# A change to a kernel

A Trainium2 kernel in raw Bass. Each change is traced through the code before it is run; then its result is given, and at the end why.

## The inputs

From the reference program:

~~~python
D_MODEL = 1024
BATCH = 1
SEQ = 256
DEPTH = 1
D_MIX = D_MODEL
D_ATT = D_MIX // 2
ATT_HEAD_DIM = 64
ATT_HEADS = D_ATT // ATT_HEAD_DIM
D_MLSTM = D_MIX - D_ATT
MLSTM_HEADS = 4
MLSTM_HEAD_DIM = D_MLSTM // MLSTM_HEADS
IN_WIDTH = 3 * D_ATT + 4 * D_MLSTM + 2 * MLSTM_HEADS
MOBA_BLOCK = 256
MOBA_TOPK = 3
MOBA_Q_CHUNK = 32
ROPE_THETA = 10000.0
MLSTM_CHUNK = 128
CONV_WIDTH = 4
N_GROUPS = 4
EXPERTS_PER_GROUP = 8
N_EXPERTS = N_GROUPS * EXPERTS_PER_GROUP
TOP_K_EXPERTS = 2
D_EXPERT = 512
MOE_BLOCK_ROWS = 256
NORM_EPS = 1e-6
NEG_INF = -1e30
DEPTH_2 = 2
N_MEM = 256
EPS = 1e-6
SEQ_WIDTH = 2 * D_MODEL
XA_HEADS = 4
XA_HEAD_DIM = D_MODEL // XA_HEADS
XA_WIDTH = XA_HEADS * XA_HEAD_DIM
MIX_WIDTH = SEQ_WIDTH + XA_WIDTH
GLA_HEADS = 4
GLA_DK = (D_MODEL // 2) // GLA_HEADS
GLA_DV = SEQ_WIDTH // GLA_HEADS
GLA_RANK = 16
GLA_TAU = 16.0
GLA_CHUNK = 64
S5_GROUP = 16
S5_GROUPS = SEQ_WIDTH // S5_GROUP
S5_STATE = 64
S5_CHUNK = 128
S5_DT_MIN = 1e-3
S5_DT_MAX = 1e-1
def setup_inputs(seed=0):
    out = dict(first_inputs(seed))
    for name, value in second_inputs(seed + 1).items():
        if name != "x":
            out[name + "_2"] = value
    return out
def setup_inputs(seed=0):
    import zlib
    import numpy as np
    out = dict(_drawn_inputs(seed))
    spreads = {}
    factors = {'norm1_g': 5.428,
     'conv_b': 8.0,
     'attn_out_g': 7.101,
     'mlstm_out_g': 8.0,
     'norm2_g': 3.912,
     'b_rg': 8.0,
     'b_re': 7.808,
     'norm_w_2': 3.109,
     'mem_norm_w_2': 8.0,
     'gla_gate_bias_2': 2.916,
     'gla_out_norm_w_2': 6.811,
     's5_lam_re_2': 200.0,
     's5_b_glu_2': 64.0,
     'final_norm_w_2': 22.489,
     's5_lam_im_2': 25.304,
     's5_log_step_2': 27.68,
     's5_b_re_2': 35.664,
     's5_b_im_2': 35.544,
     's5_c_re_2': 35.08,
     's5_c_im_2': 35.136}
    for name, (base, spread) in spreads.items():
        noise = np.random.default_rng([zlib.crc32(name.encode()), seed]).standard_normal(out[name].shape)
        drawn = base * np.exp(spread * noise) if base else spread * noise
        out[name] = jnp.asarray(drawn.astype(out[name].dtype))
    for name, factor in factors.items():
        out[name] = (out[name] * factor).astype(out[name].dtype)
    return out
~~~

## The kernel

This version passes the check below. Parts that the changes do not touch are left out, as marked.

~~~python
from contextlib import ExitStack
import numpy as np
import concourse.bass as bass
from concourse import mybir
F32 = mybir.dt.float32
I32 = mybir.dt.int32
U32 = mybir.dt.uint32
ALU = mybir.AluOpType
ACT = mybir.ActivationFunctionType
AX = mybir.AxisListType.X
P = 128
TOK = 256
TT = TOK // P
D = 1024
# ... lines 15 to 20 stand in the diff
TWO_PI = 2.0 * np.pi
TWO_PI_A = 6.28125
TWO_PI_B = float(np.float32(int((TWO_PI - TWO_PI_A) * 2 ** 21) / 2 ** 21))
TWO_PI_C = float(np.float32(TWO_PI - TWO_PI_A - TWO_PI_B))
ROUND = 12582912.0
N_ADA, N_IN, N_OUT, N_EXP = 12, 7, 2, 32
# ... lines 27 to 34 stand in the diff
T_S5_OUT = T_GLU + 8
# ... lines 36 to 44 stand in the diff
COLS = {}
_at = 0
for _name, _n in (("c", 8), ("b_ada", 32), ("norm1_g", 8), ("norm2_g", 8), ("conv_w", 32), ("conv_b", 8),
# ... lines 48 to 50 left out
N_COLS = _at
ROWS = {}
_at = 0
for _name, _n in (("b_g1", 1024), ("b_g2", 1024), ("attn_out_g", 512), ("mlstm_out_g", 512), ("norm_f_g", 1024),
                  ("b_router", 36), ("gla_bias", 512), ("gla_out_g", 512), ("final_norm", 1024)):
# ... lines 56 to 58 left out
class Core:
    def __init__(self, nc, ctx, dram):
        self.nc, self.ctx, self.dram = nc, ctx, dram
        self.ring = self.sb("ring", [P, RING, TILE])
        self.const = self.sb("const", [P, N_CONST])
        self.cols = self.sb("cols", [P, N_COLS])
        self.rows = self.sb("rows", [P, N_ROWS])
        self.x = self.sb("x", [P, TT, D])
        self.hT = self.sb("hT", [P, KD, TOK])
# ... lines 68 to 72 left out
        self.ps = ctx.enter_context(nc.psum_tensor("ps", [P, 8, 512], F32))
        self.stage_sems = None
        self.landed = [self.sem(f"weights_landed_{j}") for j in range(RING)]
        self.tile_done = self.sem("tile_done")
        self.stage_sems = []
    def sb(self, name, shape, dt=F32, ctx=None):
        return (ctx or self.ctx).enter_context(self.nc.sbuf_tensor(name, shape, dt))
    def sem(self, name):
        if self.stage_sems is None:
            return self.ctx.enter_context(self.nc.semaphore(name))
        self.stage_sems.append(self.nc.alloc_semaphore(name))
        return self.stage_sems[-1]
# ... lines 85 to 88 left out
    def c(self, name):
        a, b = CONSTS[name]
        return self.const[:, a:b]
# ... lines 92 to 99 left out
    def wait_tile(self, pe, n):
        pe.wait_ge(self.landed[n % RING], 16 * (n // RING + 1))
def bc(ap, axis, n):
    ap = ap.unsqueeze(axis)
    shape = list(ap.shape)
# ... lines 105 to 112 stand in the diff
    body = (n1 - n0) // RING
    if body > 1:
        with sp.Fori(0, body) as i:
            for j in range(RING):
                sp.wait_ge(k.tile_done, i * RING + (n0 + j - (RING - 1)))
                sp.dma_start(k.ring[:, (n0 + j) % RING, :],
                             k.dram["weights"][bass.ds(i * RING + (n0 + j), 1)].rearrange("a p n -> (a p) n")
                             ).then_inc(k.landed[(n0 + j) % RING], 16)
# ... lines 121 to 123 left out
def tm_tile(k, pe, n, lhs, out, k0=0):
# ... lines 125 to 127 left out
        for kk in range(KD):
            last = pe.matmul(out[:, t, :], lhs[:, k0 + kk, t * P:(t + 1) * P], w[:, kk, :],
                             start=(kk == 0), stop=(kk == KD - 1))
    last.then_inc(k.tile_done, 1)
def fm_tile(k, pe, n, rhs, out, k0=0):
# ... lines 133 to 135 left out
        for kk in range(KD):
            last = pe.matmul(out[:, f, :], w[:, kk, f * P:(f + 1) * P], rhs[:, k0 + kk, :],
                             start=(kk == 0), stop=(kk == KD - 1))
    last.then_inc(k.tile_done, 1)
# ... lines 140 to 144 left out
class NormT:
    def __init__(self, k, name, x, ctx, xn):
# ... lines 147 to 149 left out
        self.summed = k.sem(f"{name}_squares_summed")
        self.rstd_ready = k.sem(f"{name}_rstd_ready")
        self.scaled = k.sem(f"{name}_scaled")
        self.turned = k.sem(f"{name}_turned")
        self.done = k.sem(f"{name}_done")
    def act(self, act):
        for t in range(TT):
            act.activation(self.xn[:, t, :], self.x[:, t, :], ACT.Square,
                           accum_out=self.ss[:, t:t + 1]).then_inc(self.summed, 1)
    def pool(self, pool):
        pool.wait_ge(self.summed, TT)
        rsqrt_mean(self.k, pool, self.rstd[:], self.ss[:], D).then_inc(self.rstd_ready, 1)
# ... lines 162 to 169 left out
    def dve_out(self, dve, out, scale, shift=None):
        dve.wait_ge(self.turned, KD)
        src = self.k.ps[:, 0:4, :].rearrange("p b (f t) -> p (b f) t", f=2)
        for f in range(KD):
            dve.tensor_scalar(out[:, f, :], src[:, f, :], scale[:, f:f + 1],
                              None if shift is None else shift[:, f:f + 1], ALU.mult,
                              *(() if shift is None else (ALU.add,))).then_inc(self.done, 1)
# ... lines 177 to 180 left out
    return pool.tensor_tensor(out=out, in0=out, in1=k.c("minus_half")[:, 0:n], op=ALU.pow)
# ... lines 182 to 205 left out
def stage_modulation(k):
    nc, d = k.nc, k.dram
    with ExitStack() as ctx:
# ... lines 209 to 222 left out
        small_in, rows_in, x_in, mem_in, pos_in = (k.sem(s) for s in ("small_in", "rows_in", "x_in", "mem_in", "pos_in"))
        cexp_ready, csil_ready, row_out, angles_ready, tables_ready, cols_done = (
            k.sem(s) for s in ("cexp_ready", "csil_ready", "gate_rows_out", "angles_ready", "tables_ready", "cols_done"))
        mod_ps, row_ps = k.ps[:, 6, :], k.ps[:, 4:6, :]
        with nc.Block() as block:
            @block.sync
            def _(sp):
                sp.dma_start(k.cols[:], d["cols"]).then_inc(small_in, 16)
                sp.dma_start(k.const[:], d["consts"]).then_inc(small_in, 16)
                for n in range(RING):
                    sp.dma_start(k.ring[:, n, :], d["weights"][n]).then_inc(k.landed[n], 16)
                sp.dma_start(pos[:], d["positions"]).then_inc(pos_in, 16)
                sp.dma_start(mem[:], d["mem"]).then_inc(mem_in, 16)
                sp.dma_start(k.x[:], d["x"]).then_inc(x_in, 16)
                sp.dma_start(k.rows[:], d["rows"].partition_broadcast(P)).then_inc(rows_in, 16)
                stream(k, sp, T_ADA, T_ADA + N_ADA)
            @block.scalar
            def _(act):
                act.wait_ge(small_in, 32)
                act.activation(cexp[:], k.col("c", 0, KD), ACT.Exp, scale=-1.0).then_inc(cexp_ready, 1)
                act.wait_ge(mem_in, 16)
                norm_m.act(act)
                act.wait_ge(x_in, 16)
                norm_x.act(act)
                act.wait_ge(angles_ready, 2)
                act.activation(k.sin[:], red[:], ACT.Sin).then_inc(tables_ready, 1)
                act.activation(k.cos[:], redc[:], ACT.Sin).then_inc(tables_ready, 1)
            @block.gpsimd
            def _(pool):
                norm_m.pool(pool)
                norm_x.pool(pool)
            @block.vector
            def _(dve):
# ... lines 256 to 263 left out
                dve.sem_inc(row_out, 1)
# ... lines 265 to 268 left out
                    dve.tensor_scalar(ang[:, t, :], k.c("inv_freq"), posf[:, t:t + 1], None, ALU.mult)
# ... lines 270 to 276 left out
                for half, gate in enumerate(("b_g1", "b_g2")):
                    for j in range(2):
                        dve.wait_ge(k.tile_done, 6 * half + 5 + j)
# ... lines 280 to 321 left out
        def _(sp):
            sp.dma_start(a["w_gate"][:], k.dram["w_gate"]).then_inc(wg_in, 16)
            stream(k, sp, T_IN, T_IN + N_IN)
# ... lines 325 to 465 left out
def stage_conv(k, a):
    nc = k.nc
    with ExitStack() as ctx:
        acc = k.sb("conv_acc", [P, KD, TOK], ctx=ctx)
# ... lines 470 to 481 left out
            def _(pool):
                pool.memset(q4[:], 0.0).then_inc(arow, 1)
# ... lines 484 to 556 left out
            def _(pe):
                pe.wait_ge(m_ready, 1)
                pe.wait_ge(e_ready, 1)
                for t in range(TT):
                    last = pe.transpose(k.ps[:, t, 0:P], q4[:, t * P:(t + 1) * P], k.c("ident"))
                last.then_inc(quads_ready, 1)
def stage_mlstm(k, a):
    nc = k.nc
    with ExitStack() as ctx:
# ... lines 566 to 571 left out
        a_bc, masked, d_exp, s_raw, s_ready, kt, kw_ready, c_done, c_out, num0, num1, inter = (
            k.sem(s) for s in ("a_bc", "d_masked", "d_exp", "s_raw", "s_ready", "k_turned", "kw_ready", "c_done", "c_out",
# ... lines 574 to 579 left out
        acc = lambda i, h: k.ps[:, i + h // 2, 256 * (h % 2):256 * (h % 2) + 129]
# ... lines 581 to 609 left out
            def _(act):
                act.wait_ge(masked, 1)
                for h in range(4):
                    for t in range(TT):
                        s = slice(t * P, (t + 1) * P)
                        last = act.activation(dm[:, h, s], dm[:, h, s], ACT.Exp, bias=b_col(h, t))
                last.then_inc(d_exp, 1)
# ... lines 617 to 621 left out
                    last = dve.tensor_tensor(dm[:, :, s], abc[:, :, s], bc(k.c("causal_t"), 1, 4), ALU.add)
# ... lines 623 to 655 left out
def stage_out_projection(k, a):
    nc = k.nc
    with ExitStack() as ctx:
# ... lines 659 to 666 left out
        squares, rstd_ready, sig_exp, mix_ready, mix_turned, mixT_ready, x_ready, logits, router_in = (
            k.sem(s) for s in ("mix_squares", "head_rstd_ready", "sig_exp", "mix_ready", "mix_turned", "mixT_ready",
                               "x_ready", "logits_done", "router_in"))
        tps = k.ps[:, 0:4, :].rearrange("p b (f t) -> p (b f) t", f=2)
        groups = ((0, 512, 64, 0, 8, "attn_out_g"), (512, 1024, 128, 8, 12, "mlstm_out_g"))
        with nc.Block() as block:
# ... lines 673 to 679 stand in the diff
                act.wait_ge(x_ready, 1)
                norm.act(act)
            @block.gpsimd
# ... lines 683 to 688 left out
                    last = pool.tensor_tensor(out=rstd[:, t, :], in0=rstd[:, t, :], in1=k.c("minus_half")[:, 0:12],
                                              op=ALU.pow)
# ... lines 691 to 693 left out
            def _(dve):
# ... lines 695 to 717 left out
                for n in range(N_OUT):
                    dve.wait_ge(k.tile_done, T_OUT + n + 1)
# ... lines 720 to 728 left out
            def _(pe):
# ... lines 730 to 735 left out
                pe.wait_ge(norm.done, KD)
                pe.wait_ge(router_in, 16)
                for t in range(TT):
                    for kk in range(KD):
                        last = pe.matmul(k.ps[:, 4 + t, 0:36], k.hT[:, kk, t * P:(t + 1) * P], w_router[:, kk, :],
# ... lines 741 to 764 stand in the diff
                dve.drain()
                dve.tensor_copy(g8[:, :, 0:4], a["logits"][:, :, 0:4])
                dve.drain()
# ... lines 768 to 770 left out
                for t in range(TT):
                    dve.max_index(gi[:, t, :], gm[:, t, :], g8[:, t, :])
                    dve.tensor_scalar(ge[:, t, :], a["logits"][:, t, 0:4], gm[:, t, 0:1], None, ALU.subtract)
                dve.drain()
# ... lines 775 to 781 stand in the diff
                                      a["logits"][:, t, 4:36].rearrange("p (g e) -> p g e", g=4),
                                      bc(gmask[:, t, :], 2, 8), ALU.mult)
                dve.drain()
                dve.tensor_scalar(gmask[:], gmask[:], -NEG, NEG, ALU.mult, ALU.add)
# ... lines 786 to 790 left out
                for t in range(TT):
                    dve.max(et[:, t, :], em[:, t, :])
                dve.drain()
                for t in range(TT):
                    dve.max_index(ei[:, t, :], et[:, t, :], em[:, t, :])
# ... lines 796 to 801 stand in the diff
                dve.drain()
                dve.tensor_tensor(w1[:], w1[:], gs[:], ALU.mult)
                dve.drain()
                dve.reciprocal(w1[:], w1[:])
                dve.drain()
# ... lines 807 to 878 stand in the diff
        xn = k.sb("xn2", [P, TT, D], ctx=ctx)
        f = NormT(k, "norm_f", k.x, ctx, xn)
        g = NormT(k, "gla_norm", k.x, ctx, xn)
        x_ready, x_normed = k.sem("moe_added"), k.sem("x_normed")
        with nc.Block() as block:
            @block.vector
            def _(dve):
                dve.tensor_tensor(a["moe"][:], a["moe"][:], bc(k.row("b_g2"), 1, TT), ALU.mult)
                dve.drain()
                dve.tensor_tensor(k.x[:], k.x[:], a["moe"][:], ALU.add).then_inc(x_ready, 1)
# ... lines 889 to 897 left out
            def _(act):
                act.wait_ge(x_ready, 1)
                f.act(act)
                act.wait_ge(x_normed, 1)
                g.act(act)
            @block.gpsimd
            def _(pool):
                f.pool(pool)
                g.pool(pool)
            @block.tensor
            def _(pe):
                g.pe(pe)
def first_block(k):
    stage_modulation(k)
    with ExitStack() as ctx:
        a = {
# ... lines 914 to 918 left out
            "gate_rows": k.sb("gate_rows", [4, 2, TOK], ctx=ctx),
            "a_rows": k.sb("a_rows", [4, TOK], ctx=ctx),
            "gcol": k.sb("gcol", [P, TT, P], ctx=ctx),
# ... lines 922 to 933 stand in the diff
        stage_first_end(k, a)
def stage_tiles(k, name, first, specs, sp_extra=None, pe_extra=None, dve_extra=None):
    outs = {e: k.sem(f"{name}_out_{e}") for e in ("dve", "act")}
    nth = [sum(s[3] == spec[3] for s in specs[:m + 1]) for m, spec in enumerate(specs)]
    with k.nc.Block() as block:
        @block.sync
        def _(sp):
            if sp_extra:
                sp_extra(sp)
            stream(k, sp, first, first + len(specs))
        @block.tensor
        def _(pe):
            for m, (kind, src, k0, _engine, _write) in enumerate(specs):
                if m >= 3:
                    pe.wait_ge(outs[specs[m - 3][3]], nth[m - 3])
                if kind == "tm":
                    tm_tile(k, pe, first + m, src, pair(k, m), k0)
                else:
                    fm_tile(k, pe, first + m, src, pair_fm(k, m), k0)
            if pe_extra:
                pe_extra(pe)
        def write_out(engine, which):
            for m, (kind, _src, _k0, owner, write) in enumerate(specs):
                if owner == which:
                    engine.wait_ge(k.tile_done, first + m + 1)
                    write(engine, pair(k, m) if kind == "tm" else pair_fm(k, m)).then_inc(outs[which], 1)
        @block.vector
        def _(dve):
            write_out(dve, "dve")
            if dve_extra:
                dve_extra(dve)
        @block.scalar
        def _(act):
            write_out(act, "act")
# ... lines 968 to 976 left out
def stage_gla_gate(k, a):
    with ExitStack() as ctx:
# ... lines 979 to 983 left out
        r_done, rT_ready, g_pre, abs_ready, log_ready, g_ready, cum_done, exp_done, dec_ready, turned = (
            k.sem(s) for s in ("r_done", "rT_ready", "g_pre", "g_abs_ready", "g_log_ready", "g_ready", "cum_done",
                               "decay_exp_done", "decayed", "gla_turned"))
        q, key = a["qk"][:, :, 0:512], a["qk"][:, :, 512:1024]
        with k.nc.Block() as block:
# ... lines 989 to 1011 left out
            def _(act):
# ... lines 1013 to 1020 left out
                act.activation(a["decay"][:], k.ps[:, 6, 0:16], ACT.Exp).then_inc(exp_done, 1)
            @block.vector
            def _(dve):
# ... lines 1024 to 1035 left out
                dve.wait_ge(exp_done, 1)
# ... lines 1037 to 1043 left out
def stage_gla(k, a):
    HT = TOK // 2
    with ExitStack() as ctx:
# ... lines 1047 to 1049 left out
        att_done, att_ready, upd_done, state_ready, tile_out, o_ready, o_copied, summed, rstd_ready, o_normed, turned, gated = (
            k.sem(s) for s in ("att_done", "att_ready", "state_update_done", "state_ready", "o_tile_out", "o_ready",
# ... lines 1052 to 1055 left out
        with k.nc.Block() as block:
            @block.tensor
            def _(pe):
# ... lines 1059 to 1078 left out
                for t in range(TT):
# ... lines 1080 to 1090 left out
                    last.then_inc(o_ready, 1) if t else pe.sem_inc(o_ready, 1)
# ... lines 1092 to 1131 left out
            def _(act):
                act.wait_ge(tile_out, 1)
                act.wait_ge(o_copied, 1)
                for t in range(TT):
                    for h in range(4):
                        i = 4 * t + h
                        act.activation(junk[:], v[:, t, h * 512:(h + 1) * 512], ACT.Square,
                                       accum_out=ss[:, i:i + 1]).then_inc(summed, 1)
                        act.drain()
            @block.gpsimd
            def _(pool):
                pool.wait_ge(summed, 8)
                rsqrt_mean(k, pool, rstd[:], ss[:], 512).then_inc(rstd_ready, 1)
def stage_memory_attention(k, a, name):
    with ExitStack() as ctx:
# ... lines 1147 to 1150 left out
        scored, max_ready, exp_done, p_ready, turned, pT_ready, out_done = (
# ... lines 1152 to 1178 left out
            def _(act):
                act.wait_ge(max_ready, 1)
                for i in range(8):
                    last = act.activation(p[:, i, :], s_ps[:, i, :], ACT.Exp, bias=mx[:, i:i + 1], scale=1.0 / 16.0,
                                          accum_out=rs[:, i:i + 1])
                last.then_inc(exp_done, 1)
# ... lines 1185 to 1203 left out
def gla_layer(k):
    with ExitStack() as ctx:
        sb = lambda n, s: k.sb(n, s, ctx=ctx)
        a = {"zT": sb("gla_zT", [P, 24, TOK])}
        with ExitStack() as mid:
            sm = lambda n, s: k.sb(n, s, ctx=mid)
            a |= {"xqT": sm("gla_xqT", [P, 8, TOK]), "kmT": sm("gla_kmT", [P, 8, TOK]), "vm": sm("gla_vm", [P, TT, 1024])}
            with ExitStack() as inner:
# ... lines 1212 to 1215 left out
                def load(sp):
                    sp.dma_start(a["w_rank"][:], k.dram["w_rank"]).then_inc(low_in, 16)
                    sp.dma_start(a["w_up"][:], k.dram["w_up"]).then_inc(low_in, 16)
                    sp.wait_ge(low_in, 32)
# ... lines 1220 to 1241 left out
        def _(act):
            norm.act(act)
        @block.gpsimd
        def _(pool):
            norm.pool(pool)
        @block.vector
        def _(dve):
            norm.dve_scale(dve)
            norm.dve_out(dve, k.hT, gain)
        @block.tensor
        def _(pe):
            norm.pe(pe)
# ... lines 1254 to 1256 left out
        sb = lambda name, w: k.sb(name, [P, w], ctx=ctx)
# ... lines 1258 to 1265 left out
            def _(sp):
                for dst, name in ((lr, "lam_re_f"), (li, "lam_im_f"), (ls, "log_step_f"), (lrs, "lam_re_s"),
                                  (lis, "lam_im_s"), (lss, "log_step_s")):
                    sp.dma_start(dst[:], k.dram[name]).then_inc(lam_in, 16)
            @block.scalar
            def _(act):
                act.wait_ge(lam_in, 96)
                act.activation(dt[:], ls[:], ACT.Exp)
                act.activation(lss[:], lss[:], ACT.Exp).then_inc(dt_ready, 1)
                act.wait_ge(args_ready, 1)
                act.activation(mag[:], mag[:], ACT.Exp)
                act.activation(a["decay"][:], a["decay"][:], ACT.Exp)
                act.activation(s[:], th[:], ACT.Sin)
                act.activation(c[:], c[:], ACT.Sin).then_inc(trig_ready, 1)
# ... lines 1280 to 1316 left out
def stage_s5_scan(k, a):
    with ExitStack() as ctx:
        sb = lambda name, s: k.sb(name, s, ctx=ctx)
# ... lines 1320 to 1325 left out
        bb_ready, bu_done, u_staged, frac_ready, trig, x_ready, y_done, y_out = (
            k.sem(f"s5_{x}") for x in ("b_bar_ready", "bu_done", "u_staged", "frac_ready", "trig", "x_ready", "y_done", "y_out"))
        iota = bc(k.c("iota256"), 1, 4)
        with k.nc.Block() as block:
            @block.sync
            def _(sp):
                with sp.Fori(0, 8) as i:
                    for j in range(2):
                        f = i * 2 + j
                        sp.wait_ge(y_out, i * 2 + (1 + j))
                        sp.dma_start(braw[:, j], k.dram["s5_b"][bass.ds(f, 1)].rearrange("a p c s -> (a p) c s")).then_inc(bc_in[j], 16)
                        sp.dma_start(craw[:, j], k.dram["s5_c"][bass.ds(f, 1)].rearrange("a p q c h -> (a p) q c h")).then_inc(bc_in[j], 16)
# ... lines 1338 to 1358 left out
            def _(pe):
                with pe.Fori(0, 8) as i:
                    for j in range(2):
# ... lines 1362 to 1374 left out
                        last.then_inc(y_done, 1)
            @block.scalar
            def _(act):
                with act.Fori(0, 8) as i:
                    for j in range(2):
                        act.wait_ge(frac_ready, i * 2 + (1 + j))
                        act.activation(sin[:], frac[:], ACT.Sin, scale=6.2831845)
                        act.activation(cos[:], ang[:], ACT.Sin, scale=-6.2831845, bias=a["half_pi"][:]).then_inc(trig, 1)
            @block.vector
            def _(dve):
                dve.sem_inc(y_out, 2)
                with dve.Fori(0, 8) as i:
                    for j in range(2):
                        dve.tensor_tensor(ang[:], bc(a["turns"][:, bass.ds(i * 8 + 4 * j, 4)], 2, TOK), iota, ALU.mult)
                        dve.tensor_copy(a["u_stage"][:, j, :], a["uT"][:, bass.ds(i * 2 + j, 1), :].rearrange("p a t -> p (a t)")).then_inc(u_staged, 1)
# ... lines 1390 to 1421 left out
                        dve.wait_ge(y_done, i * 2 + (1 + j))
                        u = a["uT"][:, bass.ds(i * 2 + j, 1), :].rearrange("p a t -> p (a t)")
                        dve.scalar_tensor_tensor(out=u, in0=u, scalar=k.cols[:, bass.ds(i * 2 + (COLS["s5_d"][0] + j), 1)],
                                                 in1=k.ps[:, 4 + j, 0:TOK], op0=ALU.mult, op1=ALU.add).then_inc(y_out, 1)
def stage_glu_gate(k, a):
    sig_ready, gated = k.sem("sig_ready"), k.sem("y_gated")
    with k.nc.Block() as block:
        @block.scalar
        def _(act):
            for f in range(16):
                act.activation(a["glu"][:, f, :], a["glu"][:, f, :], ACT.Sigmoid, bias=k.col("s5_b_glu", f)).then_inc(sig_ready, 1)
        @block.vector
        def _(dve):
            z = a["zT"][:, 0:16, :]
            dve.tensor_tensor(z, z, a["uT"][:], ALU.mult)
            dve.wait_ge(sig_ready, 16)
            dve.drain()
            dve.tensor_tensor(z, z, a["glu"][:], ALU.mult)
# ... lines 1440 to 1442 left out
        def _(act):
            act.activation(a["uT"][:], a["uT"][:], ACT.Gelu_apprx_tanh)
# ... lines 1445 to 1457 left out
                def _(dve):
                    dve.memset(a["half_pi"][:], float(np.pi / 2))
# ... lines 1460 to 1487 left out
            def _(act):
                norm.act(act)
            @block.gpsimd
            def _(pool):
                norm.pool(pool)
            @block.vector
            def _(dve):
                dve.wait_ge(norm.rstd_ready, 1)
                for t in range(TT):
                    dve.scalar_tensor_tensor(out=k.x[:, t, :], in0=k.x[:, t, :], scalar=norm.rstd[:, t:t + 1],
                                             in1=k.row("final_norm"), op0=ALU.mult, op1=ALU.mult)
# ... lines 1499 to 1507 left out
def store(k, out):
    stored = k.sem("stored")
    with k.nc.Block() as block:
        @block.sync
        def _(sp):
            sp.dma_start(out.rearrange("a (t p) d -> p (a t) d", p=P), k.x[:]).then_inc(stored, 16)
            sp.wait_ge(stored, 16)
def constants():
    c = np.zeros((P, N_CONST), np.float32)
    p = np.arange(P)
    def put(name, value):
        a, b = CONSTS[name]
        c[:, a:b] = np.asarray(value, np.float32).reshape(P, -1)
    put("ident", np.eye(P))
    q = p[:, None, None] + P * np.arange(TT)[None, :, None]
# ... lines 1523 to 1529 stand in the diff
    put("one_hot4", hot)
    same = p[:, None] // 64 == p[None, :] // 64
    put("chunk_tri", same & (p[:, None] <= p[None, :]))
    put("chunk_suffix", same & (p[:, None] > p[None, :]))
# ... lines 1534 to 1539 stand in the diff
    def feature(v):
        v = v.reshape(16, 8, 1, -1)
        return np.broadcast_to(v, (16, 8, 16, v.shape[-1])).transpose(1, 2, 0, 3).reshape(P, -1)
# ... lines 1543 to 1558 left out
def kernel(**inputs):
# ... lines 1560 to 1562 left out
    def wide(w, rows=1024, width=512):
# ... lines 1564 to 1570 left out
    groups = [
        ada, wide(w_in[:, :3584]), wide(g["w_out"][0]),
        np.stack([g["w1"][0].reshape(N_EXP, KD, P, 512).transpose(0, 2, 1, 3).reshape(N_EXP, P, TILE),
                  g["w3"][0].reshape(N_EXP, KD, P, 512).transpose(0, 2, 1, 3).reshape(N_EXP, P, TILE),
                  g["w2"][0].reshape(N_EXP, 4, P, 1024).transpose(0, 2, 1, 3).reshape(N_EXP, P, TILE)],
                 axis=1).reshape(3 * N_EXP, P, TILE),
# ... lines 1577 to 1582 stand in the diff
        return v.reshape(n, P).T
    cols = np.zeros((P, N_COLS), np.float32)
    def put_col(name, value):
# ... lines 1586 to 1596 left out
    put_col("s5_d", by_feature(g["s5_d_2"][0], 16))
    put_col("s5_b_glu", by_feature(g["s5_b_glu_2"][0], 16))
    put_col("b_gate", g["b_gate"][0].reshape(2, 4).T)
# ... lines 1600 to 1606 stand in the diff
        "w_router": np.concatenate([g["w_rg"][0], g["w_re"][0]], axis=1).reshape(KD, P, 36).transpose(1, 0, 2),
        "w_rank": gla[:, 3072:3088].reshape(KD, P, 16).transpose(1, 0, 2), "w_up": g["gla_w_gate_up_2"][0],
        **s5_arrays(g),
    }
    nc = bacc.Bacc("TRN2", target_bir_lowering=False, num_devices=1)
    fed, dram = {}, {}
    for name, value in arrays.items():
        fed[f"in_{name}"] = np.ascontiguousarray(value)
        dram[name] = nc.dram_tensor(f"in_{name}", value.shape, mybir.dt.from_np(value.dtype), kind="ExternalInput").ap()
# ... lines 1616 to 1618 left out
~~~

## The check

Each version is built for the chip and then run in the instruction-level simulator with its race detector on. The run must end, and the outputs must be finite and agree with the reference within bounds. A version can fail by a data race, a semaphore race, a deadlock, NaN or inf, wrong values, a read of memory that it has not written, or a refusal by the build. The simulator fills memory that was never written with NaN and refuses most reads of bytes that still belong to an earlier tile. The race detector takes semaphore waits and drains, with what follows from them, as order. Queue order serves between TensorE's matmuls and transposes, except in the row-tile case below; on another engine it does not order a compute instruction's write after an earlier compute instruction's read, whatever the distance. It also counts as data races, when nothing orders them, two engines on one PSUM bank and 32-partition quadrant, reads included; two matmuls from different row tiles of one tiling mode into one bank and quadrant; and two Pool instructions in which different Q7 cores both read or both write the same 16 partitions, the cores being counted from each operand's start partition. A wait on an engine's compute instruction covers its earlier compute instructions. Most reads of SBUF or PSUM bytes last written under another tensor's name are refused, padding included.

## Change 1, to the kernel above

~~~diff
--- before.py
+++ after.py
@@ -15,6 +15,7 @@
 KD = D // P
 EPS = 1e-6
 NEG = -1e30
+SLOTS = 64
 RING = 3
 TILE = 4096
 PI = 3.1415925
@@ -27,8 +28,7 @@
 T_ADA = 0
 T_IN = T_ADA + N_ADA
 T_OUT = T_IN + N_IN
-T_MOE = T_OUT + N_OUT
-T_GLA = T_MOE + 3 * N_EXP
+T_GLA = T_OUT + N_OUT
 T_GLA_OUT = T_GLA + 18
 T_S5 = T_GLA_OUT + 6
 T_GLU = T_S5 + 16
@@ -36,9 +36,10 @@
 T_END = T_S5_OUT + 6
 CONSTS = {}
 _at = 0
-for _name, _n in (("ident", 128), ("causal", 512), ("causal_t", 128), ("inv_freq", 32), ("iota32", 32),
+for _name, _n in (("ident", 128), ("causal", 512), ("causal_t", 128), ("inv_freq", 32), ("iota64", 64),
                   ("one_hot4", 512), ("chunk_tri", 128), ("chunk_suffix", 128), ("chunk_ind", 2),
-                  ("iota256", 256), ("minus_half", 16)):
+                  ("iota256", 256), ("minus_half", 16),
+                  ("before", 128), ("ones", 128), ("slot_limits", 3)):
     CONSTS[_name] = (_at, _at + _n)
     _at += _n
 N_CONST = _at
@@ -105,8 +106,9 @@
     shape[axis] = n
     return ap.broadcast_to(shape)
 def stream(k, sp, used_from, used_to):
-    n0, n1 = max(used_from, 1) + RING - 1 if used_from else RING, min(used_to + RING, T_END)
-    n0 = used_from + RING
+    n0, n1 = used_from + RING, min(used_to + RING, T_END)
+    if used_to < T_GLA:
+        n1 = min(n1, T_GLA)
     def load(n, j):
         sp.wait_ge(k.tile_done, n - (RING - 1))
         sp.dma_start(k.ring[:, j, :], k.dram["weights"][n]).then_inc(k.landed[j], 16)
@@ -673,7 +675,9 @@
             @block.sync
             def _(sp):
                 sp.dma_start(w_router[:], k.dram["w_router"]).then_inc(router_in, 16)
-                stream(k, sp, T_OUT, T_OUT + N_OUT)
+                for j in range(RING):
+                    sp.wait_ge(k.tile_done, T_GLA - RING + j + 1)
+                    sp.dma_start(k.ring[:, j, :], k.dram["experts"][j]).then_inc(a["expert_landed"][j], 16)
             @block.scalar
             def _(act):
                 act.activation(sig[:], a["o_m"][:], ACT.Exp, scale=-1.0).then_inc(sig_exp, 1)
@@ -741,24 +745,31 @@
                                          start=(kk == 0), stop=(kk == KD - 1))
                 last.then_inc(logits, 1)
 def stage_route(k, a):
-    nc = k.nc
     with ExitStack() as ctx:
-        g8 = k.sb("g8", [P, TT, 8], ctx=ctx)
-        gm = k.sb("g_top", [P, TT, 8], ctx=ctx)
-        gi = k.sb("g_idx", [P, TT, 8], U32, ctx=ctx)
-        gf = k.sb("g_idx_f", [P, TT, 8], ctx=ctx)
-        ge = k.sb("g_exp", [P, TT, 4], ctx=ctx)
-        gs = k.sb("g_sum", [P, TT], ctx=ctx)
-        gmask = k.sb("g_mask", [P, TT, 4], ctx=ctx)
-        em = k.sb("e_masked", [P, TT, 32], ctx=ctx)
-        et = k.sb("e_top", [P, TT, 8], ctx=ctx)
-        ei = k.sb("e_idx", [P, TT, 8], U32, ctx=ctx)
-        ef = k.sb("e_idx_f", [P, TT, 8], ctx=ctx)
-        dl = k.sb("e_gap", [P, TT], ctx=ctx)
-        w1 = k.sb("w_first", [P, TT], ctx=ctx)
-        w2 = k.sb("w_second", [P, TT], ctx=ctx)
-        gap_ready, exp_done = k.sem("gap_ready"), k.sem("route_exp_done")
-        with nc.Block() as block:
+        sb = lambda name, s, dt=F32: k.sb(name, s, dt, ctx=ctx)
+        g8, gm, gi, gf = sb("g8", [P, TT, 8]), sb("g_top", [P, TT, 8]), sb("g_idx", [P, TT, 8], U32), sb("g_idx_f", [P, TT, 8])
+        ge, gs, gmask = sb("g_exp", [P, TT, 4]), sb("g_sum", [P, TT]), sb("g_mask", [P, TT, 4])
+        em, et = sb("e_masked", [P, TT, 32]), sb("e_top", [P, TT, 8])
+        ei, ef = sb("e_idx", [P, TT, 8], U32), sb("e_idx_f", [P, TT, 8])
+        dl, w1, w2 = sb("e_gap", [P, TT]), sb("w_first", [P, TT]), sb("w_second", [P, TT])
+        is1, is2, chosen = sb("is_first", [P, TT, 32]), sb("is_second", [P, TT, 32]), sb("chosen", [P, TT, 32])
+        over, most = sb("over", [P, 3]), sb("most", [P, 1])
+        gap_ready, exp_done, chosen_ready, ranked, h_turned = (
+            k.sem(s) for s in ("gap_ready", "route_exp_done", "chosen_ready", "ranked", "h_turned_back"))
+        with k.nc.Block() as block:
+            @block.tensor
+            def _(pe):
+                for t in range(TT):
+                    for f in range(KD):
+                        last = pe.transpose(k.ps[:, 2 * t + f // 4, (f % 4) * P:(f % 4 + 1) * P],
+                                            k.hT[:, f, t * P:(t + 1) * P], k.c("ident"))
+                last.then_inc(h_turned, 1)
+                pe.wait_ge(chosen_ready, 1)
+                pe.matmul(k.ps[:, 4, 0:32], k.c("before"), chosen[:, 0, :], start=True, stop=True)
+                pe.matmul(k.ps[:, 4, 32:64], k.c("before"), chosen[:, 1, :], start=True, stop=False)
+                pe.matmul(k.ps[:, 4, 32:64], k.c("ones"), chosen[:, 0, :], start=False, stop=True)
+                pe.matmul(k.ps[:, 5, 0:32], k.c("ones"), chosen[:, 0, :], start=True, stop=False)
+                pe.matmul(k.ps[:, 5, 0:32], k.c("ones"), chosen[:, 1, :], start=False, stop=True).then_inc(ranked, 1)
             @block.vector
             def _(dve):
                 dve.memset(g8[:], -3e38)
@@ -775,7 +786,7 @@
                 dve.tensor_copy(gf[:], gi[:])
                 dve.drain()
                 for t in range(TT):
-                    dve.tensor_scalar(gmask[:, t, :], k.c("iota32")[:, 0:4], gf[:, t, 0:1], None, ALU.is_equal)
+                    dve.tensor_scalar(gmask[:, t, :], k.c("iota64")[:, 0:4], gf[:, t, 0:1], None, ALU.is_equal)
                 dve.drain()
                 for t in range(TT):
                     dve.tensor_tensor(em[:, t, :].rearrange("p (g e) -> p g e", g=4),
@@ -796,6 +807,12 @@
                 dve.tensor_tensor(dl[:], et[:, :, 1], et[:, :, 0], ALU.subtract).then_inc(gap_ready, 1)
                 dve.drain()
                 dve.tensor_copy(ef[:], ei[:])
+                dve.drain()
+                for t in range(TT):
+                    dve.tensor_scalar(is1[:, t, :], k.c("iota64")[:, 0:32], ef[:, t, 0:1], None, ALU.is_equal)
+                    dve.tensor_scalar(is2[:, t, :], k.c("iota64")[:, 0:32], ef[:, t, 1:2], None, ALU.is_equal)
+                dve.drain()
+                dve.tensor_tensor(chosen[:], is1[:], is2[:], ALU.add).then_inc(chosen_ready, 1)
                 dve.wait_ge(exp_done, 1)
                 dve.tensor_reduce(gs[:], ge[:], AX, ALU.add)
                 dve.tensor_scalar(w1[:], dl[:], 1.0, None, ALU.add)
@@ -807,72 +824,179 @@
                 dve.tensor_tensor(w2[:], w1[:], dl[:], ALU.mult)
                 dve.drain()
                 for t in range(TT):
-                    dve.tensor_scalar(a["comb"][:, t, :], k.c("iota32"), ef[:, t, 0:1], w1[:, t:t + 1], ALU.is_equal, ALU.mult)
-                    dve.tensor_scalar(em[:, t, :], k.c("iota32"), ef[:, t, 1:2], w2[:, t:t + 1], ALU.is_equal, ALU.mult)
-                dve.drain()
-                dve.tensor_tensor(a["comb"][:], a["comb"][:], em[:], ALU.add)
-                dve.memset(a["moe"][:], 0.0)
+                    dve.tensor_scalar(is1[:, t, :], is1[:, t, :], w1[:, t:t + 1], None, ALU.mult)
+                    dve.tensor_scalar(is2[:, t, :], is2[:, t, :], w2[:, t:t + 1], None, ALU.mult)
+                dve.drain()
+                dve.tensor_tensor(a["comb"][:, :, 0:N_EXP], is1[:], is2[:], ALU.add)
+                dve.wait_ge(ranked, 1)
+                r = a["rank"][:, :, 0:N_EXP]
+                dve.scalar_tensor_tensor(out=r, in0=k.ps[:, 4, 0:64].rearrange("p (t e) -> p t e", t=TT), scalar=1.0,
+                                         in1=chosen[:], op0=ALU.add, op1=ALU.mult)
+                dve.tensor_reduce(most[:], k.ps[:, 5, 0:32], AX, ALU.max)
+                dve.drain()
+                dve.tensor_scalar(r, r, -1.0, None, ALU.add)
+                dve.tensor_tensor(over[:], most[:].broadcast_to([P, 3]), k.c("slot_limits"), ALU.is_gt)
+                dve.drain()
+                dve.tensor_scalar(a["rank"][:, :, N_EXP:N_EXP + 1], a["rank"][:, :, 0:1], -float(SLOTS), None, ALU.add)
+                dve.tensor_copy(a["comb"][:, :, N_EXP:N_EXP + 1], a["comb"][:, :, 0:1])
+                dve.tensor_reduce(most[:], over[:], AX, ALU.add)
+                dve.drain()
+                dve.tensor_scalar(a["passes"][:], most[:], 1.0, None, ALU.add)
             @block.scalar
             def _(act):
                 act.wait_ge(gap_ready, 1)
                 act.activation(ge[:], ge[:], ACT.Exp)
                 act.activation(dl[:], dl[:], ACT.Exp).then_inc(exp_done, 1)
+                act.wait_ge(h_turned, 1)
+                act.copy(a["h2"][:], k.ps[:, 0:4, :].rearrange("p (t b) c -> p t (b c)", t=TT))
 def stage_experts(k, a):
-    nc = k.nc
     with ExitStack() as ctx:
-        gate = k.sb("gate", [P, 4, TOK], ctx=ctx)
-        act_t = k.sb("act_t", [P, 4, TOK], ctx=ctx)
-        silu_done, a_ready, y_done, y_out = (k.sem(s) for s in ("silu_done", "act_ready", "y_done", "y_out"))
-        h1, h3 = (k.ps[:, 2 * i:2 * i + 2, :].rearrange("p b (f t) -> p (b f) t", f=2) for i in range(2))
-        y = k.ps[:, 4:8, :].rearrange("p (n t) c -> p n t c", n=2)
-        t0 = T_MOE // RING
-        with nc.Block() as block:
+        sb = lambda name, s: k.sb(name, s, ctx=ctx)
+        sel, selw = sb("sel", [P, TT, SLOTS]), sb("sel_weighted", [P, TT, P])
+        selT = sb("selT", [SLOTS, 2, TOK])
+        xg = sb("x_gathered", [P, KD, SLOTS])
+        gate, act_t = sb("gate", [P, 4, SLOTS]), sb("act_t", [P, 4, SLOTS])
+        y = sb("y_slots", [SLOTS, D])
+        names = ("sel_ready", "xg_done", "xg_ready", "silu_done", "act_ready", "selT_done", "selT_ready", "scattered",
+                 "y_ready", "moe_zeroed", "moe_summed")
+        sel_ready, xg_done, xg_ready, silu_done, act_ready, selT_done, selT_ready, scattered, y_ready, zeroed, summed = (
+            k.sem(n) for n in names)
+        done, landed = a["expert_tile_done"], a["expert_landed"]
+        acc = k.ps[:, 0:4, :].rearrange("p (t n) c -> p t n c", t=TT)
+        xg_ps = k.ps[:, 4, :].rearrange("p (f s) -> p f s", f=KD)
+        h1, h3 = (k.ps[:, 5, 256 * i:256 * i + 256].rearrange("p (f s) -> p f s", f=4) for i in range(2))
+        selT_ps = k.ps[:, 5, 0:TOK]
+        y_ps = k.ps[0:SLOTS, 6:8, :]
+        def passes(eng):
+            return eng.value_load(a["passes"][0:1, 0:1], min_val=1, max_val=TOK // SLOTS)
+        with k.nc.Block() as block:
             @block.sync
             def _(sp):
-                stream(k, sp, T_MOE, T_GLA)
+                n_pass = passes(sp)
+                def load(step, e):
+                    for j in range(RING):
+                        sp.wait_ge(done, step * 3 + j)
+                        sp.dma_start(k.ring[:, j, :],
+                                     k.dram["experts"][bass.ds(e * 3 + j, 1)].rearrange("a p n -> (a p) n")
+                                     ).then_inc(landed[j], 16)
+                with sp.Fori(0, n_pass) as p:
+                    with sp.Fori(1, N_EXP) as e:
+                        load(p * N_EXP + e, e)
+                    with sp.If(p < n_pass - 1):
+                        for j in range(RING):
+                            sp.wait_ge(done, p * (3 * N_EXP) + (3 * N_EXP + j))
+                            sp.dma_start(k.ring[:, j, :], k.dram["experts"][j]).then_inc(landed[j], 16)
+                for j in range(RING):
+                    sp.wait_ge(done, n_pass * (3 * N_EXP) + j)
+                    sp.dma_start(k.ring[:, j, :], k.dram["weights"][T_GLA + j]).then_inc(k.landed[j], 16)
             @block.tensor
             def _(pe):
-                with pe.Fori(0, N_EXP) as e:
-                    for j, out in ((0, h1), (1, h3)):
-                        pe.wait_ge(k.landed[j], e * 16 + 16 * (t0 + 1))
-                        pe.wait_ge(a_ready, e + 1)
-                        w = k.ring[:, j, :].rearrange("p (k n) -> p k n", k=KD)
-                        for f in range(4):
-                            for kk in range(KD):
-                                last = pe.matmul(out[:, f, :], w[:, kk, f * P:(f + 1) * P], k.hT[:, kk, :],
-                                                 start=(kk == 0), stop=(kk == KD - 1))
-                        last.then_inc(k.tile_done, 1)
-                    pe.wait_ge(k.landed[2], e * 16 + 16 * (t0 + 1))
-                    pe.wait_ge(a_ready, e + 2)
-                    pe.wait_ge(y_out, e + 1)
-                    w = k.ring[:, 2, :].rearrange("p (k n) -> p k n", k=4)
-                    for n in range(2):
+                n_pass = passes(pe)
+                def gather():
+                    for f in range(KD):
                         for t in range(TT):
-                            for f in range(4):
-                                last = pe.matmul(y[:, n, t, :], act_t[:, f, t * P:(t + 1) * P], w[:, f, n * 512:(n + 1) * 512],
-                                                 start=(f == 0), stop=(f == 3))
-                    last.then_inc(k.tile_done, 1)
+                            last = pe.matmul(xg_ps[:, f, :], a["h2"][:, t, f * P:(f + 1) * P], sel[:, t, :],
+                                             start=(t == 0), stop=(t == TT - 1))
+                    last.then_inc(xg_done, 1)
+                def turn_selection():
+                    for t in range(TT):
+                        last = pe.transpose(selT_ps[:, t * P:(t + 1) * P], selw[:, t, :], k.c("ident"))
+                    last.then_inc(selT_done, 1)
+                def scatter(b, start=False, stop=False):
+                    for t in range(TT):
+                        for n in range(2):
+                            last = pe.matmul(acc[:, t, n, :], selT[:, b, t * P:(t + 1) * P], y[:, n * 512:(n + 1) * 512],
+                                             start=start, stop=stop, skip_group_check=True)
+                    return last
+                pe.wait_ge(zeroed, 1)
+                pe.sem_inc(done, 2)
+                scatter(1, start=True)
+                pe.wait_ge(sel_ready, 1)
+                gather()
+                turn_selection()
+                with pe.Fori(0, n_pass) as p:
+                    with pe.Fori(0, N_EXP // 2) as i:
+                        for b in range(2):
+                            s = p * N_EXP + i * 2 + b
+                            pe.wait_ge(xg_ready, s + 1)
+                            pe.wait_ge(selT_ready, s + 1)
+                            for j, out in ((0, h1), (1, h3)):
+                                pe.wait_ge(landed[j], s * 16 + 16)
+                                w = k.ring[:, j, :].rearrange("p (k n) -> p k n", k=KD)
+                                for f in range(4):
+                                    for kk in range(KD):
+                                        last = pe.matmul(out[:, f, :], w[:, kk, f * P:(f + 1) * P], xg[:, kk, :],
+                                                         start=(kk == 0), stop=(kk == KD - 1))
+                                last.then_inc(done, 1)
+                            pe.wait_ge(sel_ready, s + 2)
+                            gather()
+                            pe.wait_ge(y_ready, s + 1)
+                            scatter(1 - b).then_inc(scattered, 1)
+                            pe.wait_ge(act_ready, s + 2)
+                            turn_selection()
+                            pe.wait_ge(landed[2], s * 16 + 16)
+                            w = k.ring[:, 2, :].rearrange("p (k n) -> p k n", k=4)
+                            for n in range(2):
+                                for f in range(4):
+                                    last = pe.matmul(y_ps[:, n, :], act_t[:, f, :], w[:, f, n * 512:(n + 1) * 512],
+                                                     start=(f == 0), stop=(f == 3))
+                            last.then_inc(done, 1)
+                pe.wait_ge(y_ready, n_pass * N_EXP + 1)
+                scatter(1, stop=True).then_inc(summed, 1)
             @block.scalar
             def _(act):
-                with act.Fori(0, N_EXP) as e:
-                    act.wait_ge(k.tile_done, e * 3 + T_MOE + 1)
-                    act.wait_ge(a_ready, e + 1)
-                    act.activation(gate[:], h1, ACT.Silu).then_inc(silu_done, 1)
+                n_pass = passes(act)
+                act.wait_ge(zeroed, 1)
+                act.wait_ge(selT_done, 1)
+                act.copy(selT[:, 0, :], selT_ps[0:SLOTS, :]).then_inc(selT_ready, 1)
+                with act.Fori(0, n_pass) as p:
+                    with act.Fori(0, N_EXP // 2) as i:
+                        for b in range(2):
+                            s = p * N_EXP + i * 2 + b
+                            act.wait_ge(done, s * 3 + 4)
+                            act.wait_ge(act_ready, s + 1)
+                            act.activation(gate[:], h1, ACT.Silu).then_inc(silu_done, 1)
+                            act.wait_ge(scattered, s + 1)
+                            act.wait_ge(selT_done, s + 2)
+                            act.copy(selT[:, 1 - b, :], selT_ps[0:SLOTS, :]).then_inc(selT_ready, 1)
+                            act.wait_ge(done, s * 3 + 5)
+                            act.copy(y[:].rearrange("p (n c) -> p n c", n=2), y_ps[:]).then_inc(y_ready, 1)
             @block.vector
             def _(dve):
-                dve.sem_inc(a_ready, 1)
-                dve.sem_inc(y_out, 1)
-                with dve.Fori(0, N_EXP) as e:
-                    dve.wait_ge(silu_done, e + 1)
-                    dve.wait_ge(k.tile_done, e * 3 + T_MOE + 2)
-                    dve.tensor_tensor(act_t[:], gate[:], h3, ALU.mult).then_inc(a_ready, 1)
-                    dve.wait_ge(k.tile_done, e * 3 + T_MOE + 3)
+                n_pass = passes(dve)
+                def select(e):
                     for t in range(TT):
-                        for n in range(2):
-                            o = a["moe"][:, t, n * 512:(n + 1) * 512]
-                            last = dve.scalar_tensor_tensor(out=o, in0=y[:, n, t, :], in1=o, op0=ALU.mult, op1=ALU.add,
-                                                            scalar=a["comb"][:, t, bass.ds(e, 1)])
-                    last.then_inc(y_out, 1)
+                        r = a["rank"][:, t, e]
+                        dve.tensor_scalar(sel[:, t, :], k.c("iota64"), r, None, ALU.is_equal)
+                        last = dve.tensor_scalar(selw[:, t, 0:SLOTS], k.c("iota64"), r, a["comb"][:, t, e], ALU.is_equal, ALU.mult)
+                    return last
+                dve.memset(y[:], 0.0)
+                dve.memset(selT[:], 0.0)
+                dve.memset(selw[:], 0.0)
+                dve.drain()
+                dve.sem_inc(zeroed, 1)
+                dve.sem_inc(y_ready, 1)
+                dve.sem_inc(act_ready, 1)
+                select(slice(0, 1)).then_inc(sel_ready, 1)
+                dve.wait_ge(xg_done, 1)
+                dve.tensor_copy(xg[:], xg_ps[:]).then_inc(xg_ready, 1)
+                with dve.Fori(0, n_pass) as p:
+                    with dve.Fori(0, N_EXP // 2) as i:
+                        for b in range(2):
+                            s = p * N_EXP + i * 2 + b
+                            dve.wait_ge(xg_done, s + 1)
+                            dve.wait_ge(selT_done, s + 1)
+                            select(bass.ds(i * 2 + (b + 1), 1)).then_inc(sel_ready, 1)
+                            dve.wait_ge(silu_done, s + 1)
+                            dve.wait_ge(done, s * 3 + 4)
+                            dve.tensor_tensor(act_t[:], gate[:], h3, ALU.mult).then_inc(act_ready, 1)
+                            dve.wait_ge(xg_done, s + 2)
+                            dve.tensor_copy(xg[:], xg_ps[:]).then_inc(xg_ready, 1)
+                    dve.drain()
+                    dve.tensor_scalar(a["rank"][:], a["rank"][:], -float(SLOTS), None, ALU.add)
+                    dve.drain()
+                dve.wait_ge(summed, 1)
+                dve.tensor_copy(a["moe"][:].rearrange("p t (n c) -> p t n c", n=2), acc[:])
 def stage_first_end(k, a):
     nc = k.nc
     with ExitStack() as ctx:
@@ -922,12 +1046,17 @@
             "mix": k.sb("mix", [P, TT, D], ctx=ctx),
             "logits": k.sb("logits", [P, TT, 36], ctx=ctx),
         }
+        a["expert_landed"] = [k.sem(f"expert_landed_{j}") for j in range(RING)]
+        a["expert_tile_done"] = k.sem("expert_tile_done")
         stage_in_projection(k, a)
         stage_attention(k, a)
         stage_conv(k, a)
         stage_mlstm(k, a)
         stage_out_projection(k, a)
-        a["comb"] = k.sb("comb", [P, TT, 32], ctx=ctx)
+        a["comb"] = k.sb("comb", [P, TT, N_EXP + 1], ctx=ctx)
+        a["rank"] = k.sb("rank", [P, TT, N_EXP + 1], ctx=ctx)
+        a["passes"] = k.sb("passes", [P, 1], I32, ctx=ctx)
+        a["h2"] = k.sb("h2", [P, TT, D], ctx=ctx)
         a["moe"] = k.sb("moe", [P, TT, D], ctx=ctx)
         stage_route(k, a)
         stage_experts(k, a)
@@ -1523,7 +1652,7 @@
     put("causal", np.where(np.arange(TOK)[None, None, :] <= q, 0.0, NEG))
     put("causal_t", np.where(p[:, None] <= p[None, :], 0.0, NEG))
     put("inv_freq", np.tile(np.float32(10000.0) ** (-np.arange(32, dtype=np.float32) / np.float32(32)), (P, 1)))
-    put("iota32", np.tile(np.arange(32), (P, 1)))
+    put("iota64", np.tile(np.arange(64), (P, 1)))
     hot = np.zeros((P, 4, P))
     for h in range(4):
         hot[h, h] = 1.0
@@ -1534,6 +1663,9 @@
     put("chunk_ind", p[:, None] // 64 == np.arange(2)[None, :])
     put("iota256", np.tile(np.arange(TOK), (P, 1)))
     put("minus_half", np.full((P, 16), -0.5))
+    put("before", p[:, None] < p[None, :])
+    put("ones", np.ones((P, P)))
+    put("slot_limits", np.tile(SLOTS * np.arange(1, 4), (P, 1)))
     return c
 def s5_arrays(g):
     lam_re, lam_im, step = g["s5_lam_re_2"][0], g["s5_lam_im_2"][0], g["s5_log_step_2"][0]
@@ -1577,6 +1709,7 @@
         wide(gla[:, :3072]), wide(gla[:, 3088:]), kv[0], wide(g["w_out_2"][0]),
         wide(g["s5_w_in_2"][0]), kv[1], wide(g["s5_w_glu_2"][0]), wide(g["w_out_2"][1]),
     ]
+    experts = groups.pop(3)
     weights = np.concatenate(groups, axis=0)
     assert weights.shape[0] == T_END
     def by_feature(v, n):
@@ -1600,7 +1733,7 @@
     rows = np.concatenate([b_ada[2], b_ada[5], g["attn_out_g"][0], g["mlstm_out_g"][0], g["norm_f_g"], g["b_rg"][0],
                            g["b_re"][0], g["gla_gate_bias_2"][0], g["gla_out_norm_w_2"][0], g["final_norm_w_2"]])
     arrays = {
-        "weights": weights, "cols": cols, "rows": rows, "consts": constants(),
+        "weights": weights, "experts": experts, "cols": cols, "rows": rows, "consts": constants(),
         "positions": g["positions"].reshape(TT, P).T,
         "x": g["x"].reshape(TT, P, D).transpose(1, 0, 2), "mem": g["mem_2"].reshape(TT, P, D).transpose(1, 0, 2),
         "w_gate": w_in[:, 3584:].reshape(KD, P, 8).transpose(1, 0, 2),
~~~

### Trace

1. The hunks.
- `SLOTS = 64`; `T_MOE` goes, so `T_GLA = T_OUT + N_OUT` = 12+7+2 = 21.
- Constants `iota64`, `before`, `ones`, `slot_limits`.
- `stream`: `n0`, `n1` rewritten, with a clamp to `T_GLA`.
- `stage_out_projection`: `stream` is replaced by three expert loads on `expert_landed[j]`.
- `stage_route`: transposes into banks 0-3, rank matmuls into banks 4 and 5; `is1`, `is2`, `chosen`, `rank`, `passes`, `h2`.
- `stage_experts`: gather, scatter, dynamic `n_pass`. `acc` is banks 0-3, `xg_ps` bank 4, `h1`, `h3` and `selT_ps` bank 5, `y_ps` banks 6-7.
- `first_block`: new buffers and semaphores. Host: `experts = groups.pop(3)`.

2. Streaming. `stream(T_IN=12, 19)` gives n0=15, n1=min(22,21)=21, so tiles 15..20 are loaded. Tiles 19 and 20 are the out-projection tiles, so the removed stream had nothing left to fetch before `T_GLA`. Tiles 18, 19, 20 sit in slots 0, 1, 2. The expert load into slot j waits `tile_done >= 21-3+j+1` = 19+j, which is the completion of tile 18+j. `landed[j]` has had 7 loads (112); the final loads of tiles 21..23 bring 128, and `wait_tile` for n=21 asks 16·(7+1)=128. The counts agree.

3. Host. `groups` is ada, w_in, w_out, experts, so index 3 is the expert stack of shape [96, P, TILE], and `e*3+j` is at most 95.

4. Semaphore lifetime. `expert_landed` is made through `k.sem` while `stage_sems` is a list, and it must live from before `stage_in_projection` to `stage_experts`. The lines that may release stage semaphores (85-88) are left out. Nothing is concluded from them.

5. Route, TensorE. Each transpose writes 128 columns of bank `2t + f//4`; `act.copy` of banks 0-3 waits `h_turned`. VectorE touches none of banks 0-3 in the printed lines of this block. In bank 4 the second group's `start=True` comes after the first group has ended, and it clears bits, not data. The third matmul adds onto columns 32:64, whose bits the second set. VectorE reads banks 4 and 5 after `ranked`, on the last matmul, with one PSUM input per instruction.

6. Route, VectorE neighbours. `ef` → drain → `is1`/`is2` → drain → `chosen`. `is1` is read by the `chosen` add and rewritten later; the drains of the `w1` chain lie between. `most` is written, drained, read by `over`, drained, rewritten, drained, read for `passes`. `r` is rewritten, then drained before column 32 is formed from column 0. The `comb` add is followed by two drains before the copy of `comb[:, :, 0:1]`. All are closed by drains.

7. Ring in `stage_experts`. `done` starts at 2 by `pe.sem_inc(done, 2)`. Step s raises it to 3s+3, 3s+4, 3s+5. The load for step s+1, slot j waits 3(s+1)+j: for step 1 that is 3, 4, 5; for step 31 it is 93, 94, 95. `landed[j] >= 16s+16` is met by the preload at s=0. With one pass the final loads wait 96, 97, 98, and `done` ends at 3·31+5 = 98. ScalarE's `3s+4` and `3s+5` match h3 and y.

8. Can the loop lock up? At s=0 TensorE needs `xg_ready` 1 and `selT_ready` 1, both from the prologues. VectorE's `select` needs `xg_done` 1 and `selT_done` 1, then gives `sel_ready` 2. TensorE gathers and scatters (`y_ready` 1 is preset), then waits `act_ready` 2. That comes from the multiply after `silu_done` 1, which needs only `done` 4 and `act_ready` 1. The chain advances each trip; at s=31 `y_ready` reaches 33 = `n_pass * N_EXP + 1`.

9. Bank 5. h1 and h3 writes wait `selT_ready >= s+1`, the copy of the previous transpose. ScalarE reads h1 only at `done >= 3s+4`, after h3 has ended. VectorE reads h3 after `silu_done`. `turn_selection` waits `act_ready >= s+2`, which follows both reads. The next step's h1 follows the copy. No two engines meet there.

10. Banks 4, 6, 7 and the SBUF buffers.
- `gather` at step s rewrites `xg_ps` after `xg_ready >= s+1`.
- The copy into `xg` waits `xg_done >= s+2`, on a matmul issued after the h matmuls that read `xg`.
- `sel` and `selw` are rewritten after `xg_done` and `selT_done >= s+1`.
- `act_t` at s+1 waits `done >= 3s+7`, which covers the y matmuls of s.
- `gate` is rewritten after `act_ready >= s+1`.
- `y_ps` writes at step s follow `y_ready >= s+1`, the copy of step s−1.
- `y` is rewritten after `scattered >= s+1`. `selT[:, 1-b]` is rewritten after the same wait on `scatter(1-b)`.
- The prologue copy into `selT[:, 0]` and `scatter(1, start=True)` touch different halves.

11. Same-engine neighbours on VectorE. The prologue `select` follows the drain after the memsets. Between two `select` calls, `xg_done >= s+1` derives from `sel_ready >= s+1`, so the rewrites are ordered. The prologue copy into `xg` and the next one are ordered through `xg_ready` → TensorE → `xg_done`. The `rank` update has a drain on each side. On ScalarE, `y` copies are ordered by `y_ready` → `scattered`.

12. Row tiles. The scatter has K=64 on partitions 0-63 into banks 0-3, always the same row tile. All other matmuls have K=128 and go to banks 4-7. No bank receives two row tiles.

13. Accumulation. `scatter(1, start=True)` writes zeros (`selT`, `y` were memset) into four separate banks, 512 columns each, which sets all bits. No later `start=True` lands in banks 0-3. The scatter at s=0 adds zero. At step s, `selT[:, 1-b]` holds the selection of step s−1, since step s−2 wrote half `1-(s%2)`. The last step has b=1 and uses half 1, which the closing `scatter(1, stop=True)` reads.

14. Values. The rank is (count before + 1)·chosen − 1, so −1 for unchosen tokens, which matches no slot. Column 32 is column 0 minus 64, and serves expert 0 of the next pass; `i*2 + b + 1` ends at 32. After the pass all 33 columns drop by 64, which keeps that relation. `passes` is 1 plus the limits 64, 128, 192 exceeded, at most 4. In the last step the selection from column 32 is gathered but never scattered. Empty slots give silu(0)·0 = 0. `moe` is now written whole by the final copy, so the removed memset is not needed.

15. Semaphore races. `zeroed`, `y_ready`, `act_ready` get sequencer increments after `dve.drain()`. The later increments of `y_ready` by ScalarE depend on `scattered`, which waited on the preset. The increment of 2 on `done` precedes the matmul increments, and no wait asks for less than 3.

16. Space. The growth is mainly `h2` at 8 KiB per partition and about 11.5 KiB in the expert stage, against 8 KiB removed there. The total cannot be formed because allocations are left out. `value_load`, `sp.If` and nested `Fori` with register bounds: the Trainium skill does not say what the builder allows.

17. Weighing. No printed line gives a fault. The riskiest new access is the sharing of bank 5 by `h1`, `h3` and `selT_ps`, closed by `pe.wait_ge(act_ready, s + 2)` and `pe.wait_ge(selT_ready, s + 1)`. The remaining risk is a build refusal over registers, dynamic control flow or space, then the unseen semaphore release. The version is expected to pass.

Verdict before the run: it passes the check (chance of passing: 57 in 100).

### Result

The version passed the check.

## Why change 1 passed

A near version failed with a data race:

~~~text
PsumBankConflict: PSUM bank conflict (core 0): Activation READ(ps) and the earlier PE WRITE(ps) both use PSUM bank 5, partitions 0-31, and nothing orders them: the earlier instruction is PE instruction #767 and engine Activation is only synchronized with PE instructions through #757.
Prior Instruction I-1713 :  PE Matmult out=[dt.float32@ps_set+2880:[[4096, 128], [1, 64]]] in=[dt.float32@x_gathered_set+64:[[512, 128], [1, 64]], dt.float32@ring_set+4736:[[12288, 128], [1, 128]]] start_tensor_calc=False stop_tensor_calc=False tile_size=(128, 128) tile_position=(0, 0) 
[cut]
~~~

From that version to this one (the hunks that bear on the fault; 6 others are left out):

~~~diff
--- before.py
+++ after.py
@@ -910,4 +910,5 @@
                     return last
                 pe.wait_ge(zeroed, 1)
+                pe.sem_inc(done, 2)
                 scatter(1, start=True)
                 pe.wait_ge(sel_ready, 1)
@@ -948,16 +949,16 @@
                 act.wait_ge(zeroed, 1)
                 act.wait_ge(selT_done, 1)
-                act.copy(selT[:, 0, :], selT_ps[:]).then_inc(selT_ready, 1)
+                act.copy(selT[:, 0, :], selT_ps[0:SLOTS, :]).then_inc(selT_ready, 1)
                 with act.Fori(0, n_pass) as p:
                     with act.Fori(0, N_EXP // 2) as i:
                         for b in range(2):
                             s = p * N_EXP + i * 2 + b
-                            act.wait_ge(done, s * 3 + 1)
+                            act.wait_ge(done, s * 3 + 4)
                             act.wait_ge(act_ready, s + 1)
                             act.activation(gate[:], h1, ACT.Silu).then_inc(silu_done, 1)
                             act.wait_ge(scattered, s + 1)
                             act.wait_ge(selT_done, s + 2)
-                            act.copy(selT[:, 1 - b, :], selT_ps[:]).then_inc(selT_ready, 1)
-                            act.wait_ge(done, s * 3 + 3)
+                            act.copy(selT[:, 1 - b, :], selT_ps[0:SLOTS, :]).then_inc(selT_ready, 1)
+                            act.wait_ge(done, s * 3 + 5)
                             act.copy(y[:].rearrange("p (n c) -> p n c", n=2), y_ps[:]).then_inc(y_ready, 1)
             @block.vector
~~~

The weakest place is PSUM bank 5. `h1` takes columns 0-255 and `h3` columns 256-511 of the same bank. The deciding rule is in the check's statement and in the Trainium skill, "PSUM — Partial Sum Buffer": two engines on one bank and 32-partition quadrant collide even at different columns.

Here `done` is preset by `pe.sem_inc(done, 2)`, so step s raises it to 3s+3 (h1), 3s+4 (h3) and 3s+5 (y). `act.wait_ge(done, s * 3 + 4)` therefore holds the Silu until the h3 matmuls have ended.

The near version had no preset, so the counts were 3s+1, 3s+2 and 3s+3, and ScalarE waited `s * 3 + 1`, which covers h1 only. The message names the earlier write as I-1713, out offset 2880 = 5·512 + 320, which is `h3[:, 1, :]`. Its weights at 4736 = 4096 + 512 + 128 are ring slot 1. The Activation read is cut from the message, but the instruction numbers place it. This write is the tenth h3 matmul (eight for f=0, then kk=0 and kk=1 of f=1), so #757, ten before #767, is the last h1 matmul. The ScalarE read that follows the wait on that matmul is `act.activation(gate[:], h1, ACT.Silu)`.

The other `done` wait in that diff moved by 2, the preset; this one moved by 3. The skill page reports such collisions as errors on trn2. Neither version was run on a chip.

The trace in hindsight. Step 9 decided it: "ScalarE reads h1 only at `done >= 3s+4`, after h3 has ended", with the counts of step 7. Step 17 named bank 5 as the risk but cited the two TensorE waits, not this ScalarE wait, which the near run shows is needed.

Step 12, "All other matmuls have K=128 and go to banks 4-7", speaks of `stage_experts` and holds there.

Step 4 (semaphore release) and step 16 (space, `value_load`, `sp.If`, nested `Fori`) rested on left-out lines or unknown builder behaviour; the pass settles them for the build and simulator. Step 5's claim on VectorE and banks 0-3 covered printed lines only.

To carry over. When two matmul outputs are packed into one PSUM bank, check that a reader of the first waits for the semaphore count of the last TensorE write to that bank in the trip that does not itself wait for that reader, not just for its own columns. Recount that value including any preset increment.
